# Hybrid Gated DeltaNet and RWKV-7 block with routed mixture of experts

A Trainium2 kernel in raw Bass, and a series of changes to it. Each change is traced through the code, then its result is given.

The kernel normalises 256 tokens, projects them panel by panel, runs a gated delta rule and an RWKV-style recurrence, merges both branches and adds a routed expert layer. Each engine has its own instruction stream, and counted semaphores alone order them. The sync engine loads weight panels into three slots of `ring`, TensorE accumulates two 256-column halves per unit in one of the `HB = 6` PSUM banks, and ScalarE and VectorE empty the banks. The projection loop makes two trips of 18 units, and `mm_ready` counts finished units for both the panel loads and the readers. Later stages reuse `scr`, `arena` and the eight banks, with sums of squares, `Sqrt`, reciprocal and `spread` matmuls carrying the per-head normalisations.

## The inputs

The reference program's inputs, by name, type and shape:

~~~text
x: float32 [1, 256, 1024]
norm_mix: float32 [1, 1024]
w_in: float32 [1, 1024, 9488]
gdn_conv: float32 [1, 4, 3072]
gdn_A_log: float32 [1, 8]
gdn_dt_bias: float32 [1, 8]
gdn_norm: float32 [1, 128]
rwkv_mu: float32 [1, 3328]
rwkv_w0: float32 [1, 1024]
rwkv_w2: float32 [1, 64, 1024]
rwkv_a0: float32 [1, 1024]
rwkv_a2: float32 [1, 64, 1024]
rwkv_g2: float32 [1, 128, 1024]
rwkv_k_k: float32 [1, 1024]
rwkv_k_a: float32 [1, 1024]
rwkv_r_k: float32 [1, 16, 64]
rwkv_ln_w: float32 [1, 1024]
rwkv_ln_b: float32 [1, 1024]
proj_a: float32 [1, 1024, 1024]
proj_b: float32 [1, 1024, 1024]
w_out: float32 [1, 1024, 1024]
norm_ffn: float32 [1, 1024]
router_w: float32 [1, 1024, 32]
router_b: float32 [1, 32]
w_gate_up: float32 [1, 32, 1024, 2048]
b_gate_up: float32 [1, 32, 2048]
w_down: float32 [1, 32, 1024, 1024]
b_down: float32 [1, 32, 1024]
norm_final: float32 [1024]
~~~

## The kernel

This version passes the check below. Parts that the changes do not touch are left out, as marked.

~~~python
from contextlib import ExitStack
from math import exp
import numpy as np
import concourse.bass as bass
from concourse import mybir
F32 = mybir.dt.float32
I32 = mybir.dt.int32
U32 = mybir.dt.uint32
U8 = mybir.dt.uint8
ALU = mybir.AluOpType
ACT = mybir.ActivationFunctionType
AX = mybir.AxisListType
P = 128
T = 256
NT = T // P
D = 1024
KT = D // P
HEADS = 8
NE = 32
SLOTS = 64
PANEL = 512
EPS = 1e-6
GN_EPS = 64e-5
DECAY = exp(-0.5)
GLU_ALPHA, GLU_LIMIT = 1.702, 7.0
C_Q, C_K, C_V, C_Z, C_B, C_A = 0, 1024, 2048, 3072, 4096, 4104
C_R, C_RK, C_RV, C_LORA, C_GA, C_GB = 4112, 5136, 6160, 7184, 7440, 8464
K_ID, K_ONE, K_BLK, K_INC, K_STR, K_M4, K_SEL, K_IOTA, K_COL, K_UNI, K_DUO = 0, 128, 256, 384, 512, 640, 1152, 2176, 2304, 2320, 2336
K_N = 2368
LEVELS = 7
ROWS_A = 8 + 4 * 24
PB = 128
(P_MU, P_A0, P_KK, P_KA, P_RK, P_LNW, P_LNB, P_NF, P_GN) = (PB + r for r in (0, 26, 34, 42, 50, 58, 66, 74, 82))
ROWS_B = 83
# ... lines 35 to 54 left out
    c[:, K_COL + 8:K_COL + 16] = [b * slots if b * slots < T else 1e9 for b in range(8)]
    m = np.zeros((P, LEVELS - 1, 2, P), np.float32)
    for lv in range(LEVELS - 1):
        b = 1 << lv
        low = ((t[:, None] // (2 * b)) == (t[None] // (2 * b))) & ((t[:, None] // b) % 2 == 1) & ((t[None] // b) % 2 == 0)
        m[:, lv, 0], m[:, lv, 1] = low, low.T
    return c, m.reshape(P, -1)
def hybrid_block(nc, A, slots=SLOTS):
    ctx = ExitStack()
    with ctx:
        def sb(name, shape, dt=F32):
            return ctx.enter_context(nc.sbuf_tensor(name, shape, dt))
        sems = {}
        def S(name):
            if name not in sems:
                sems[name] = ctx.enter_context(nc.semaphore(name))
            return sems[name]
        cst = sb("cst", [P, K_N])
        msk = sb("msk", [P, (LEVELS - 1) * 2 * P], U8)
        lvl = sb("lvl", [P, 2 * P], U8)
        par = sb("par", [P, 2 * P])
        omm = sb("omm", [P, 26])
        omka = sb("omka", [P, 8])
        small = sb("small", [P, 256])
        lora = sb("lora", [P, 2, T])
        x = sb("x", [P, NT, D])
        ring = sb("ring", [P, 6 * 2048])
        scr = sb("scr", [P, 6 * 2048])
        arena = sb("arena", [P, 11 * 2048])
        passes = sb("passes", [1, 1], I32)
        ps = ctx.enter_context(nc.psum_tensor("ps", [P, 8, 512], F32))
        rows = scr[0:8, 10240:10240 + 6 * T].rearrange("p (w t) -> p w t", w=6)
        R = [arena[:, 2048 * r:2048 * (r + 1)] for r in range(11)]
        W3 = [r.rearrange("p (m t) -> p m t", m=8) for r in R]
        W4 = [r.rearrange("p (c m t) -> p c m t", c=2, m=8) for r in R]
        def C(k, n=P, rows_=P):
            return cst[0:rows_, k:k + n]
        ident, ones, blk = C(K_ID), C(K_ONE), C(K_BLK)
        incl, strict = C(K_INC), C(K_STR)
        def col(j):
            return cst[:, K_COL + j:K_COL + j + 1]
        def uni(h):
            return cst[:, K_UNI + 7 - h:K_UNI + 15 - h]
        def duo(m):
            return cst[:, K_DUO + 14 - 2 * m:K_DUO + 30 - 2 * m]
        def spread(m, duos=False):
            return cst[64:80, K_SEL + P * m:K_SEL + P * (m + 1)] if duos else cst[0:8, K_SEL + P * m:K_SEL + P * (m + 1)]
        def cols8(j, n=T, k=8):
            return par[:, j:j + k].unsqueeze(2).broadcast_to([P, k, n])
        panel = [ring[:, s * 4096:(s + 1) * 4096].rearrange("p (k c) -> p k c", k=KT) for s in range(3)]
        hT = W3[0]
        KQ = arena[:, 2048:6144].rearrange("p (h c w t) -> p h c w t", h=8, c=2, w=2)
        AR = arena[:, 2048:6144].rearrange("p (m c w t) -> p m c w t", m=8, c=2, w=2)
        BK = arena[:, 6144:10240].rearrange("p (m c w t) -> p m c w t", m=8, c=2, w=2)
        MM = scr[:, 0:8192].rearrange("p (u w t) -> p u w t", u=16, w=4)
        TI = scr[:, 8192:10240].rearrange("p (u t) -> p u t", u=16)
        TI2 = scr[:, 8192:10240]
        GN2 = scr[0:8, 0:512]
        ON = R[1][0:8, 0:T]
        RN, RV = R[1][64:80, 0:T], R[0][64:80, 0:T]
        QDt = R[4][:, 0:1024]
        TT = scr[:, 10240:12288].rearrange("p (u t) -> p u t", u=16)
        Ep = scr[:, 0:2064].rearrange("p (m c t) -> p m c t", m=8, c=2)
        En = scr[:, 2064:4112].rearrange("p (m c t) -> p m c t", m=8, c=2)
        AA, T1, SQ = (scr[:, 4112 + 2048 * n:6160 + 2048 * n] for n in range(3))
        LS = ring[:, 4096:8192]
# ... lines 121 to 154 left out
        def gu_slot(s):
            return ring[:, s * 2048:(s + 1) * 2048] if s < 6 else scr[:, (s - 6) * 2048:(s - 5) * 2048]
        def dn_slot(s):
            return scr[:, (s + 2) * 2048:(s + 3) * 2048].rearrange("p (k c) -> p k c", k=2)
# ... lines 159 to 161 left out
        HB = 6
        @block.sync
        def _(sp):
            def load(dst, src, sem):
                sp.dma_start(dst, src).then_inc(S(sem), 16)
# ... lines 167 to 181 left out
            with sp.Fori(0, 2) as i:
                for j in range(9):
                    sp.wait_ge(S("mm_ready"), 18 * i + (MM0 + 2 * j - 2))
                    load(panel[(1 + j) % 3], w_in[:, :, bass.ds(512 * i + first[j], PANEL)], f"panel_in{(1 + j) % 3}")
            sp.wait_ge(S("mm_ready"), MM0 + 2 + 2 * 16)
            load(LS[0:64, 0:1024], A["rwkv_w2"].rearrange("l r c -> (l r) c"), "panel_in1")
            load(LS[64:128, 0:1024], A["rwkv_a2"].rearrange("l r c -> (l r) c"), "panel_in1")
            load(LS[:, 1024:2048], A["rwkv_g2"].rearrange("l r c -> (l r) c"), "panel_in1")
            load(LS[0:1, 2048:3072], A["rwkv_w0"], "panel_in1")
            def gate_up(it, e, s):
                sp.wait_ge(S("gu_used"), 8 * it + (s + 1))
                load(gu_slot(s), w_gu[:, bass.ds(8 * e + s, 1), :].rearrange("p k c -> p (k c)"), f"gu_in{s}")
            def down(it, e, s):
                sp.wait_ge(S("dn_used"), 4 * it + (s + 1))
                load(dn_slot(s), w_dn[:, bass.ds(8 * e + 2 * s, 2), :], f"dn_in{s}")
            def biases(it, e):
                sp.wait_ge(S("brow_used"), it + 1)
                for n in range(2):
                    load(brow[n], b_gu[bass.ds(e, 1), 1024 * n:1024 * (n + 1)], "brow_in")
            for q in range(6):
                sp.wait_ge(*[(S("mm_ready"), MM0 + 36), (S("mm_ready"), MM0 + 38), (S("gg_ready"), 4),
                             (S("pj_ready"), 2), (S("pj_ready"), 4), (S("pj_ready"), 6)][q])
                load(panel[(20 + q) % 3], w_proj[q // 2][:, :, PANEL * (q % 2):PANEL * (q % 2 + 1)], f"panel_in{(20 + q) % 3}")
# ... lines 205 to 218 left out
            def expert(it, e):
                for s in range(8):
                    gate_up(it, e, s)
                biases(it, e)
                for s in range(4):
                    down(it, e, s)
# ... lines 225 to 236 left out
        def _(pe):
# ... lines 238 to 242 left out
            tr(ps[:, 6, 0:ROWS_A], R[7][0:ROWS_A, 0:P], cst[0:ROWS_A, 0:ROWS_A])
            tr(ps[:, 6, P:P + ROWS_B], R[7][0:ROWS_B, P:2 * P], cst[0:ROWS_B, 0:ROWS_B]).then_inc(S("par_T"), 1)
            pe.wait_ge(S("xs_ready"), 2)
            xs = R[10].rearrange("p (c d) -> p c d", c=2)
            for k in range(KT):
                for c in range(NT):
                    ins = tr(ps[:, k // 2, 256 * (k % 2) + P * c:256 * (k % 2) + P * (c + 1)], xs[:, c, P * k:P * (k + 1)], ident)
            ins.then_inc(S("xT_ready"), 1)
            pe.wait_ge(S("hT_ready"), 1)
            pe.wait_ge(S("panel_in0"), 32)
            for f, (c0, w) in enumerate(((256, 8), (264, 8))):
                for k in range(KT):
                    ins = mm(ps[0:8, 0, T * f:T * (f + 1)], panel[0][:, k, c0:c0 + w], hT[:, k, :], start=k == 0, stop=k == KT - 1)
            ins.then_inc(S("mm_ready"), 1)
            for f in range(2):
                for k in range(KT):
                    ins = mm(ps[:, 1, T * f:T * (f + 1)], panel[0][:, k, P * f:P * (f + 1)], hT[:, k, :], start=k == 0, stop=k == KT - 1)
            ins.then_inc(S("mm_ready"), 1)
            with pe.Fori(0, 2) as i:
                for u in range(18):
                    j, half = u // 2, u % 2
                    if half == 0:
                        pe.wait_ge(S(f"panel_in{(1 + j) % 3}"), 48 * i + 16 * (j // 3 + (3 if (1 + j) % 3 == 0 else 1)))
                    pe.wait_ge(S("act_first"), 18 * i + (u - 3) if u >= 4 else (13 + u) * i + 2)
                    pe.wait_ge(S("dve_free"), 14 * i + (min(u - 6, 13) + 3 if u >= 6 else min(u + 1, 2)))
                    for f in range(2):
                        for k in range(KT):
                            ins = mm(ps[:, (2 + u) % HB, T * f:T * (f + 1)],
                                     panel[(1 + j) % 3][:, k, P * (2 * half + f):P * (2 * half + f + 1)], hT[:, k, :],
                                     start=k == 0, stop=k == KT - 1)
                    ins.then_inc(S("mm_ready"), 1)
            pe.wait_ge(S("act_first"), 38)
            pe.wait_ge(S("dve_free"), 30)
            for u in range(8):
                pe.wait_ge(S("gsq_ready"), u + 1)
                for f in range(2):
                    h, w = 2 * (u // 2) + f, u % 2
                    ins = mm(ps[0:8, (7, 5)[w], 0:T], uni(h), scr[:, 512 * u + T * f:512 * u + T * (f + 1)],
                             start=h == 0, stop=h == HEADS - 1)
            ins.then_inc(S("norm_sums"), 1)
            pe.wait_ge(S("gate_row"), 5)
            for w in range(4):
                for c in range(NT):
                    ins = tr(ps[:, 6, 8 * (2 * w + c):8 * (2 * w + c) + 8], rows[0:8, w, P * c:P * (c + 1)], cst[0:8, 0:8])
            ins.then_inc(S("tb_ready"), 1)
            pe.wait_ge(S("conv_done"), 12)
            for w in range(4):
                for q in range(4):
                    ins = tr(ps[:, w, P * q:P * (q + 1)], W3[4][:, 4 * (w % 2) + q, P * (w // 2):P * (w // 2 + 1)], ident)
                ins.then_inc(S("vT_ready"), 1)
            pe.wait_ge(S("norm_inverse"), 1)
            for h in range(HEADS):
                if h >= 2:
                    pe.wait_ge(S("norm_used"), h - 1)
                mm(ps[:, 4 + h % 2, :], spread(h), GN2, start=True, stop=True).then_inc(S("norm_spread"), 1)
            pe.wait_ge(S("vT_read"), 4)
            pe.wait_ge(S("norm_used"), 8)
            for h in range(HEADS):
                b = 2 * (h % 2)
# ... lines 302 to 307 left out
            def inverse(v):
                WS = R[9] if v else R[0]
# ... lines 310 to 385 left out
            for u in range(4):
                c, n = u // 2, u % 2
                b = (0, 1, 4, 5)[u]
                mm(ps[:, b, :], lora[0:64, 0, P * c:P * (c + 1)], LS[0:64, 512 * n:512 * (n + 1)], start=True, stop=False)
                mm(ps[:, b, :], cst[0:1, K_ONE:K_ONE + P], LS[0:1, 2048 + 512 * n:2560 + 512 * n], start=False, stop=True).then_inc(S("rz_ready"), 1)
            pe.wait_ge(S("norm_inverse"), 2)
            for h in range(HEADS):
# ... lines 393 to 395 left out
            for m in range(8):
                b = (2, 3, 6, 7)[m // 2]
                pe.wait_ge(S("norm_used"), m // 2 + 9)
                ins = mm(ps[:, b, T * (m % 2):T * (m % 2 + 1)], LS[64:128, P * m:P * (m + 1)], lora[64:128, 0, :], start=True, stop=True)
                if m % 2:
                    ins.then_inc(S("raa_ready"), 1)
            SG = R[0].rearrange("p (c d) -> p c d", c=2)
# ... lines 403 to 415 left out
            for m in range(8):
                ins = mm(ps[:, (3, 6, 7, 2)[m // 2], T * (m % 2):T * (m % 2 + 1)], spread(m, True), RN, start=True, stop=True)
                if m % 2:
                    ins.then_inc(S("norm_spread"), 1)
            pe.wait_ge(S("norm_used"), 16)
            pe.wait_ge(S("rrk_ready"), 1)
            for q in range(4):
                mm(ps[:, (2, 3, 6, 7)[q], :], blk, SQ[:, 512 * q:512 * (q + 1)], start=True, stop=True).then_inc(S("rbn_ready"), 1)
            V = R[0].rearrange("p (c d) -> p c d", c=2)
            for hf in range(2):
# ... lines 426 to 449 left out
                YS, KB = R[9][:, 0:512], R[9][:, 1024:2048]
                SS = R[9][:, 512:768]
# ... lines 452 to 499 left out
                ins = mm(ps[64:80, 0, 0:T], duo(m), R[0][:, T * m:T * (m + 1)], start=m == 0, stop=m == 7)
            ins.then_inc(S("norm_sums"), 1)
            pe.wait_ge(S("rmu_read"), 4)
            for m in range(8):
                ins = mm(ps[:, 4 + m // 2, T * (m % 2):T * (m % 2 + 1)], LS[:, 1024 + P * m:1024 + P * (m + 1)], lora[:, 1, :], start=True, stop=True)
                if m % 2:
                    ins.then_inc(S("gg_ready"), 1)
            pe.wait_ge(S("norm_inverse"), 4)
            for m in range(8):
                ins = mm(ps[:, m // 2, T * (m % 2):T * (m % 2 + 1)], spread(m, True), RV, start=True, stop=True)
                if m % 2:
                    ins.then_inc(S("norm_spread"), 1)
            pe.wait_ge(S("norm_used"), 12)
            pe.wait_ge(S("norm_used"), 20)
            for u in range(8):
                q = u // 2
                if u == 4:
                    pe.wait_ge(S("yb_ready"), 1)
                if u % 2 == 0:
                    pe.wait_ge(S(f"panel_in{(20 + q) % 3}"), (16 * 7, 16 * 9, 16 * 11, 16 * 8)[q])
                src = W3[5] if u < 4 else W3[10]
                for f in range(2):
                    for k in range(KT):
                        ins = mm(ps[:, u, T * f:T * (f + 1)], panel[(20 + q) % 3][:, k, P * (2 * (u % 2) + f):P * (2 * (u % 2) + f + 1)],
                                 src[:, k, :], start=k == 0, stop=k == KT - 1)
                ins.then_inc(S("pj_ready"), 1)
            pe.wait_ge(S("merged"), 1)
            for n in range(2):
                pe.wait_ge(S(f"panel_in{(24 + n) % 3}"), (16 * 10, 16 * 12)[n])
                for c in range(NT):
                    for k in range(KT):
# ... lines 531 to 556 left out
            for c in range(NT):
                for n in range(2):
                    mm(ps[:, 2 * c + n, :], gT[:, P * c:P * (c + 1)], bdn[:, 512 * n:512 * (n + 1)], start=True, stop=False, skip_group_check=True)
            def scatter(par_, banks=range(4), last=False):
                for bank in banks:
                    c, n = bank // 2, bank % 2
                    ins = mm(ps[:, bank, :], PgT[:, par_, c, :], ysb[:, par_, 512 * n:512 * (n + 1)], start=False, stop=last, skip_group_check=True)
                return ins
            def gather(half):
                for k in range(4):
                    for c in range(NT):
                        kk = 4 * half + k
                        ins = mm(ps[:, 7, P * k:P * (k + 1)], H2[:, c, P * kk:P * (kk + 1)], Psel[:, c, :], start=c == 0, stop=c == NT - 1)
                ins.then_inc(S("xg_ready"), 1)
            def expert(it, pair, par_, q):
# ... lines 572 to 589 left out
                pe.wait_ge(S("sel_made"), pair + 2)
                pe.wait_ge(S("pt_copied") if q == 0 else S("xg_copied"), pair + 1 if q == 0 else it + 2)
                gather(q)
                pe.wait_ge(S("y_copied"), it + 1)
# ... lines 594 to 619 left out
            pe.wait_ge(S("y_copied"), NE * n + 1)
            scatter(1, last=True).then_inc(S("sum_ready"), 1)
        @block.scalar
        def _(act):
            af = nc.scalar.activation
            act.wait_ge(S("x_in"), 16)
            for c in range(NT):
                ins = af(R[9][:, D * c:D * (c + 1)], x[:, c, :], ACT.Square, accum_out=ss[:, c:c + 1])
            ins.then_inc(S("act_step"), 1)
            act.wait_ge(S("act_step"), 1)
            act.wait_ge(S("cst_in"), 16)
            af(rstd, ss, ACT.Sqrt, scale=1.0 / D, bias=col(0)).then_inc(S("ss_ready"), 1)
            act.wait_ge(S("mm_ready"), MM0 + 1)
            af(rows[0:8, 5, :], ps[0:8, 0, T:2 * T], ACT.Copy).then_inc(S("act_first"), 1)
            act.wait_ge(S("mm_ready"), MM0 + 2)
            act.wait_ge(S("par_ready"), 1)
            af(lora[:, 0, :], ps[:, 1, 0:T], ACT.Copy, scale=omm[:, 24:25])
            af(lora[:, 1, :], ps[:, 1, T:2 * T], ACT.Copy, scale=omm[:, 25:26]).then_inc(S("act_first"), 1)
            act.wait_ge(S("dve_free"), 1)
            af(rows[:, 1, :], rows[:, 4, :], ACT.Sigmoid).then_inc(S("gate_row"), 1)
            act.wait_ge(S("row_in"), 32)
            act.wait_ge(S("gate_row"), 2)
            af(negA, alog, ACT.Exp)
            af(rows[:, 3, :], rows[:, 3, :], ACT.Exp).then_inc(S("act_step"), 1)
            act.wait_ge(S("act_step"), 2)
            af(rows[:, 3, :], rows[:, 3, :], ACT.Ln, bias=cst[0:8, K_COL + 3:K_COL + 4]).then_inc(S("gate_row"), 1)
            act.wait_ge(S("gate_row"), 4)
            af(rows[:, 2, :], rows[:, 0, :], ACT.Exp)
            af(rows[:, 3, :], rows[:, 3, :], ACT.Exp).then_inc(S("gate_row"), 1)
            with act.Fori(0, 2) as i:
                for u in range(18):
                    j, half = u // 2, u % 2
                    b = (2 + u) % HB
                    act.wait_ge(S("mm_ready"), 18 * i + (MM0 + 3 + u))
                    if u < 6:
                        if u:
                            act.wait_ge(S("conv_done"), 6 * i + u)
                        for f in range(2):
                            ins = af(R[3][:, T * f:T * (f + 1)], ps[:, b, T * f:T * (f + 1)], ACT.Copy,
                                     scale=par[:, bass.ds(4 * i + (8 + 24 * 3 + 8 * j + 2 * half + f), 1)])
                        ins.then_inc(S("act_first"), 1)
                        act.wait_ge(S("dve_free"), 14 * i + (u + 3))
                        af(R[3][:, 512:1024], R[3][:, 0:512], ACT.Sigmoid).then_inc(S("act_sig"), 1)
                    elif u < 8:
                        if u == 6:
                            act.wait_ge(S("conv_done"), 6 * i + 6)
                        af(R[3][:, 1024 + 512 * half:1536 + 512 * half], ps[:, b, :], ACT.Sigmoid).then_inc(S("act_first"), 1)
                    elif u < 14:
                        for f in range(2):
                            t = 8 * (j - 4) + 2 * half + f
                            ins = af(R[4 + j][:, bass.ds(1024 * i + T * (2 * half + f), T)], ps[:, b, T * f:T * (f + 1)], ACT.Copy,
                                     scale=omm[:, bass.ds(4 * i + t, 1)])
                        ins.then_inc(S("act_first"), 1)
                    else:
                        af(R[6 + (j - 7)][:, bass.ds(1024 * i + 512 * half, 512)], ps[:, b, :], ACT.Sigmoid).then_inc(S("act_first"), 1)
            act.wait_ge(S("dve_free"), 2)
            af(lora[0:64, 0, :], lora[0:64, 0, :], ACT.Tanh)
            af(lora[:, 1, :], lora[:, 1, :], ACT.Sigmoid).then_inc(S("lora_act"), 1)
            act.wait_ge(S("msk_read"), 1)
            act.wait_ge(S("conv_done"), 12)
            for u in range(8):
                af(scr[:, 512 * u:512 * (u + 1)].rearrange("p (h c t) -> p h c t", h=2, c=2), KQ[:, 2 * (u // 2):2 * (u // 2) + 2, :, u % 2, :],
                   ACT.Square).then_inc(S("gsq_ready"), 1)
            act.wait_ge(S("norm_sums"), 1)
            af(GN2[:, 0:T], ps[0:8, 7, 0:T], ACT.Sqrt, bias=cst[0:8, K_COL:K_COL + 1])
            af(GN2[:, T:2 * T], ps[0:8, 5, 0:T], ACT.Sqrt, scale=float(P), bias=cst[0:8, K_COL + 1:K_COL + 2]).then_inc(S("norm_roots"), 1)
            for w in range(4):
                act.wait_ge(S("vT_ready"), w + 1)
                af(R[3][:, 1024 * (w // 2) + 512 * (w % 2):1024 * (w // 2) + 512 * (w % 2) + 512], ps[:, w, :], ACT.Copy).then_inc(S("vT_read"), 1)
            for h in range(HEADS):
                o = 1024 * (h % 2)
                DM, EG = TI2[:, o:o + 256], TI2[:, o + 768:o + 896]
                act.wait_ge(S("gd_ready"), h + 1)
                af(DM, DM, ACT.Exp)
                af(EG, ps[:, 2 * (h % 2), P:2 * P], ACT.Exp).then_inc(S("ge_ready"), 1)
            def inverse(v):
                WS = R[9] if v else R[0]
                act.wait_ge(*[(S("head_done"), 8), (S("prep_done"), 2), (S("rot_ready"), 1)][v])
                if v == 1:
                    act.wait_ge(S("rbn_ready"), 4)
                af(TI, ident.unsqueeze(1).broadcast_to([P, 16, P]), ACT.Copy).then_inc(S("ti_ready"), 1)
                with act.Fori(0, LEVELS - 2) as l:
                    for g in range(4):
                        act.wait_ge(S("w_ready"), 4 * l + (24 * v + g + 1))
                        af(WS[:, 512 * g:512 * (g + 1)], ps[:, g, :], ACT.Copy).then_inc(S("w_copied"), 1)
                for g in range(4):
                    act.wait_ge(S("w_ready"), 24 * v + 4 * (LEVELS - 2) + g + 1)
                    af(WS[64:P, 512 * g:512 * (g + 1)].rearrange("p (u t) -> p u t", u=4)[:, :, 0:64],
                       ps[64:P, g, 0:T].rearrange("p (u t) -> p u t", u=4), ACT.Copy).then_inc(S("w_copied"), 1)
            inverse(0)
            U = scr[:, 8192:10240]
            two = lambda r: r.rearrange("p (b c) -> p b c", b=2)
            act.wait_ge(S("gu0_ready"), 1)
            af(two(U[:, 0:1024]), ps[:, 0:2, :], ACT.Copy).then_inc(S("gu0_copied"), 1)
            act.wait_ge(S("gs1_ready"), 1)
            af(two(R[4][:, 1024:2048]), ps[:, 4:6, :], ACT.Copy).then_inc(S("gs1_copied"), 1)
            act.wait_ge(S("gu1_ready"), 1)
            af(two(U[:, 1024:2048]), ps[:, 2:4, :], ACT.Copy).then_inc(S("gu1_copied"), 1)
            for q in range(4):
                act.wait_ge(S("got_ready"), q + 1)
                af(R[1][:, 512 * q:512 * (q + 1)], ps[:, (0, 1, 4, 5)[q], :], ACT.Square).then_inc(S("osq_ready"), 1)
            act.wait_ge(S("norm_sums"), 2)
            af(ON, ps[0:8, 2, 0:T], ACT.Sqrt, scale=1.0 / P, bias=cst[0:8, K_COL:K_COL + 1]).then_inc(S("norm_roots"), 1)
            for u in range(4):
                act.wait_ge(S("rz_ready"), u + 1)
                af(R[0][:, 512 * u:512 * (u + 1)], ps[:, (0, 1, 4, 5)[u], :], ACT.Sigmoid).then_inc(S("rz_read"), 1)
            for m in range(8):
                act.wait_ge(S("raa_ready"), m // 2 + 1)
                af(AA[:, T * m:T * (m + 1)], ps[:, (2, 3, 6, 7)[m // 2], T * (m % 2):T * (m % 2 + 1)], ACT.Sigmoid,
                   bias=par[:, P_A0 + m:P_A0 + m + 1]).then_inc(S("raa_read"), 1)
            act.wait_ge(S("norm_sums"), 3)
            af(RN, ps[64:80, 2, 0:T], ACT.Sqrt, bias=cst[64:80, K_COL:K_COL + 1]).then_inc(S("norm_roots"), 1)
            act.wait_ge(S("rcc_ready"), 1)
            af(Ep[:, :, :, 0], cc.rearrange("p (m c) -> p m c", m=8), ACT.Exp)
# ... lines 734 to 741 left out
            for hf in range(2):
                if hf == 0:
                    for w in range(4):
                        act.wait_ge(S("rv_ready"), w + 1)
                        af(R[0][:, 1024 * (w // 2) + 512 * (w % 2):1024 * (w // 2) + 512 * (w % 2) + 512], ps[:, (6, 7, 2, 3)[w], :], ACT.Copy).then_inc(S("rv_read"), 1)
                inverse(1 + hf)
                for c in range(NT):
                    act.wait_ge(S("ry_ready"), 2 * hf + c + 1)
                    if c == 0:
                        af(R[9][:, 0:512], ps[:, 0, :], ACT.Copy).then_inc(S("ry_copied"), 1)
                    else:
                        pair = R[9][:, 0:512].rearrange("p (m w v) -> p m w v", m=4, w=2)
# ... lines 754 to 756 left out
                    act.wait_ge(S("ru_ready"), 2 * hf + c + 1)
                    af(scr[:, 8192 + 512 * c:8704 + 512 * c], ps[:, (1, 6)[c], :], ACT.Copy, scale=-1.0).then_inc(S("ru_copied"), 1)
                act.wait_ge(S("rot_ready"), hf + 1)
                af(two(R[10][:, 1024 * hf:1024 * (hf + 1)]), ps[:, 2:4, :], ACT.Copy).then_inc(S("rot_read"), 1)
            for q in range(4):
                act.wait_ge(S("rmu_read"), q + 1)
                af(R[0][:, 512 * q:512 * (q + 1)], R[10][:, 512 * q:512 * (q + 1)], ACT.Square).then_inc(S("rvs_ready"), 1)
            act.wait_ge(S("norm_sums"), 4)
            af(RV, ps[64:80, 0, 0:T], ACT.Sqrt, scale=1.0 / 64, bias=cst[64:80, K_COL + 2:K_COL + 3]).then_inc(S("norm_roots"), 1)
            act.wait_ge(S("x1_ready"), 4)
            for c in range(NT):
                ins = af(R[1][:, D * c:D * (c + 1)], x[:, c, :], ACT.Square, accum_out=small[:, 128 + c:129 + c])
            ins.then_inc(S("act_step"), 1)
            act.wait_ge(S("act_step"), 3)
            af(small[:, 130:132], small[:, 128:130], ACT.Sqrt, scale=1.0 / D, bias=col(0)).then_inc(S("ms2_ready"), 1)
            act.wait_ge(S("top_ready"), 1)
            for c in range(NT):
                ins = af(tmp32[:, c, :], lg[:, c, :], ACT.Exp, bias=nmx[:, c:c + 1])
            ins.then_inc(S("lgexp_ready"), 1)
            def expert(it):
                act.wait_ge(S("glu_ready"), it + 1)
                af(sgm, glu, ACT.Sigmoid, scale=GLU_ALPHA).then_inc(S("sig_ready"), 1)
            act.wait_ge(S("passes_known"), 1)
            n = act.value_load(passes[0:1, 0:1], min_val=1, max_val=T // slots)
# ... lines 781 to 787 left out
            act.wait_ge(S("act_step"), 4)
            af(small[:, 134:136], small[:, 132:134], ACT.Sqrt, scale=1.0 / D, bias=col(0)).then_inc(S("ms3_ready"), 1)
        @block.vector
        def _(dve):
            V = nc.vector
            steps = [0]
            def then(ins):
                steps[0] += 1
                ins.then_inc(S("dve_step"), 1)
                dve.wait_ge(S("dve_step"), steps[0])
            def bc(ap, n, axis=2, shape=None):
                return ap.unsqueeze(axis).broadcast_to(shape)
            dve.wait_ge(S("ss_ready"), 1)
# ... lines 801 to 809 left out
            for k in range(KT):
                ins = V.tensor_scalar(hT[:, k, :], ps[:, k // 2, T * (k % 2):T * (k % 2 + 1)], par[:, k:k + 1], None, ALU.mult)
            ins.then_inc(S("hT_ready"), 1)
            dve.wait_ge(S("msk_in"), 16)
            V.tensor_copy(msk[:, :], scr[:, 0:(LEVELS - 1) * 2 * P]).then_inc(S("msk_read"), 1)
            dve.wait_ge(S("act_first"), 1)
            V.tensor_copy(rows[0:8, 4, :], ps[0:8, 0, 0:T]).then_inc(S("dve_free"), 1)
# ... lines 817 to 836 left out
            with dve.Fori(0, 2) as i:
                for u in range(14):
# ... lines 839 to 862 left out
                    else:
# ... lines 864 to 868 left out
                        ins.then_inc(S("dve_free"), 1)
            dve.wait_ge(S("norm_roots"), 1)
            V.reciprocal(GN2, GN2).then_inc(S("norm_inverse"), 1)
            for h in range(HEADS):
                dve.wait_ge(S("norm_spread"), h + 1)
                v = KQ[:, h, :, :, :].rearrange("p c w t -> p w c t")
                V.tensor_tensor(v, v, ps[:, 4 + h % 2, :].rearrange("p (w c t) -> p w c t", w=2, c=2), ALU.mult).then_inc(S("norm_used"), 1)
            dve.wait_ge(S("tb_ready"), 1)
            then(V.tensor_copy(small[:, 64:128], ps[:, 6, 0:64]))
# ... lines 878 to 881 left out
            def differences(h):
                dve.wait_ge(S("head_ready"), h + 1)
                for c in range(NT):
                    ins = V.tensor_scalar(work(h)[0][:, P * c:P * (c + 1)], ps[:, 2 * (h % 2), P * c:P * (c + 1)], tb[:, 0, c, h:h + 1], 0.0, ALU.subtract, ALU.min)
                ins.then_inc(S("gd_ready"), 1)
            differences(0)
            for h in range(HEADS):
                b = 2 * (h % 2)
                DM, DI, DS, EG = work(h)
# ... lines 891 to 934 left out
            X = R[0][:, 0:1024]
# ... lines 936 to 964 left out
            V.tensor_scalar(ncc, cc, -1.0, None, ALU.mult)
            V.tensor_tensor(dsc, dsv, ccv[:, :, 1], ALU.subtract).then_inc(S("rcc_ready"), 1)
            m4 = lambda r: r.rearrange("p (m c t) -> p m c t", m=8, c=2)
            dve.wait_ge(S("rsq_ready"), 1)
            V.tensor_tensor(m4(R[9]), m4(R[9]), BK[:, :, :, 1, :], ALU.mult).then_inc(S("rk_ready"), 1)
            dve.wait_ge(S("norm_roots"), 3)
            V.reciprocal(RN, RN).then_inc(S("norm_inverse"), 1)
            for q in range(4):
                o = T1[:, 512 * q:512 * (q + 1)]
                dve.wait_ge(S("norm_spread"), q + 13)
                V.tensor_tensor(o, ps[:, (3, 6, 7, 2)[q], :], o, ALU.mult).then_inc(S("norm_used"), 1)
            dve.wait_ge(S("norm_used"), 16)
            V.tensor_tensor(AA, T1, AA, ALU.mult).then_inc(S("rta_ready"), 1)
            dve.wait_ge(S("rta_ready"), 1)
# ... lines 979 to 1011 left out
            dve.wait_ge(S("rmu_read"), 4)
            dve.wait_ge(S("norm_roots"), 4)
            V.reciprocal(RV, RV).then_inc(S("norm_inverse"), 1)
            for m in range(8):
# ... lines 1016 to 1019 left out
                if m % 2:
                    ins.then_inc(S("norm_used"), 1)
            dve.wait_ge(S("norm_used"), 20)
            dve.wait_ge(S("r8_ready"), 1)
            then(V.tensor_tensor(R[10], R[10], R[8], ALU.add))
# ... lines 1025 to 1085 left out
            def choose():
                for q in range(2):
                    for c in range(NT):
                        s = slice(64 * q, 64 * q + 64)
                        V.tensor_scalar(Psel[:, c, s], iot[:, s], cur[:, q, c:c + 1], None, ALU.is_equal)
                        ins = V.tensor_scalar(Pgat[:, c, s], iot[:, s], cur[:, q, c:c + 1], cur[:, q, 2 + c:3 + c], ALU.is_equal, ALU.mult)
                ins.then_inc(S("sel_made"), 1)
# ... lines 1093 to 1098 left out
            v2 = lambda r: r.rearrange("p (b f) -> p b f", b=2)
            def take_tokens(halves_before, par_, half):
                k = slice(4 * half, 4 * half + 4)
                dve.wait_ge(S("xg_ready"), halves_before + 1)
                V.tensor_tensor(xgT[:, par_, k, :], ps[:, 7, :].rearrange("p (k s) -> p k s", k=4), nfeat[:, k, :], ALU.mult).then_inc(S("xg_copied"), 1)
# ... lines 1104 to 1129 left out
            with dve.Fori(0, n) as b:
                with dve.Fori(0, NE // 4) as i:
                    for w in range(4):
                        expert(NE * b + 4 * i + w, NE // 2 * b + 2 * i + w // 2, 4 * i + w, w // 2, w % 2)
                V.tensor_scalar(tab[:, :, 0:2], tab[:, :, 0:2], -float(slots), None, ALU.add).then_inc(S("pass_done"), 1)
                dve.wait_ge(S("pass_done"), b + 1)
            dve.wait_ge(S("sum_ready"), 1)
            V.tensor_tensor(x[:, :, :].rearrange("p c d -> p (c d)"), ps[:, 0:4, :].rearrange("p b c -> p (b c)"),
                            x[:, :, :].rearrange("p c d -> p (c d)"), ALU.add).then_inc(S("x2_ready"), 1)
            dve.wait_ge(S("ms3_ready"), 1)
            dve.wait_ge(S("nf_in"), 16)
            then(V.reciprocal(small[:, 134:136], small[:, 134:136]))
            for c in range(NT):
                ins = V.scalar_tensor_tensor(out=R[1][:, D * c:D * (c + 1)], in0=x[:, c, :], scalar=small[:, 134 + c:135 + c], in1=nfb,
                                             op0=ALU.mult, op1=ALU.mult)
            ins.then_inc(S("y_ready"), 1)
        @block.gpsimd
        def _(pool):
            G = nc.gpsimd
            pool.wait_ge(S("got_ready"), 4)
            G.tensor_tensor(T1.rearrange("p (m t) -> p m t", m=8), W3[9], cols8(P_KK), ALU.mult).then_inc(S("pool_step"), 1)
            pool.wait_ge(S("pool_step"), 1)
            G.tensor_tensor(SQ, T1, T1, ALU.mult).then_inc(S("rsq_ready"), 1)
            pool.wait_ge(S("norm_sums"), 3)
            pool.wait_ge(S("rk_ready"), 1)
            G.tensor_tensor(SQ, R[8], R[9], ALU.mult).then_inc(S("pool_step"), 1)
            pool.wait_ge(S("pool_step"), 2)
            G.tensor_tensor(SQ.rearrange("p (m t) -> p m t", m=8), SQ.rearrange("p (m t) -> p m t", m=8), cols8(P_RK), ALU.mult).then_inc(S("rrk_ready"), 1)
            pool.wait_ge(S("rexp_done"), 2)
            G.tensor_tensor(BK[:, 4:8, :, 1, :], R[9].rearrange("p (m c t) -> p m c t", m=8, c=2)[:, 4:8], En[:, 4:8], ALU.mult).then_inc(S("rbk_ready"), 1)
            eye = ident.unsqueeze(1).broadcast_to([P, 16, P])
            pool.wait_ge(S("rbn_ready"), 4)
            G.tensor_copy(TT, eye).then_inc(S("tt_ready"), 1)
            pool.wait_ge(S("rbn_read"), 4)
            G.tensor_tensor(W3[8], W3[8], cols8(P_LNB), ALU.add).then_inc(S("r8_ready"), 1)
            pool.wait_ge(S("rot_ready"), 1)
            G.tensor_copy(TT, eye).then_inc(S("tt_ready"), 1)
_NAMES = ["x", "norm_mix", "w_in", "gdn_conv", "gdn_A_log", "gdn_dt_bias", "gdn_norm", "rwkv_mu", "rwkv_w0", "rwkv_w2", "rwkv_a0",
          "rwkv_a2", "rwkv_g2", "rwkv_k_k", "rwkv_k_a", "rwkv_r_k", "rwkv_ln_w", "rwkv_ln_b", "proj_a", "proj_b", "w_out", "norm_ffn",
          "router_w", "router_b", "w_gate_up", "b_gate_up", "w_down", "b_down", "norm_final"]
def kernel(**inputs):
# ... lines 1171 to 1180 left out
    for full, a in arrays.items():
        aps[full[3:]] = nc.dram_tensor(full, a.shape, _mybir.dt.from_np(a.dtype), kind="ExternalInput").ap()
    aps["out"] = nc.dram_tensor("out_0", (1, T, D), F32, kind="ExternalOutput").ap()
# ... lines 1184 to 1187 left out
~~~

## The check

Each version is built for the chip and then run in the instruction-level simulator with its race detector on. The run must end, and the outputs must be finite and agree with the reference within bounds. A version can fail by a data race (a PSUM bank conflict among them), a semaphore race, a deadlock, NaN or inf, wrong values, a read of memory that it has not written, or a refusal by the build. The simulator fills memory that was never written with NaN and refuses most reads of bytes that still belong to an earlier tile.

## Change 1, to the kernel above

~~~diff
--- before.py
+++ after.py
@@ -682,7 +682,7 @@
                    ACT.Square).then_inc(S("gsq_ready"), 1)
             act.wait_ge(S("norm_sums"), 1)
             af(GN2[:, 0:T], ps[0:8, 7, 0:T], ACT.Sqrt, bias=cst[0:8, K_COL:K_COL + 1])
-            af(GN2[:, T:2 * T], ps[0:8, 5, 0:T], ACT.Sqrt, scale=float(P), bias=cst[0:8, K_COL + 1:K_COL + 2]).then_inc(S("norm_roots"), 1)
+            af(GN2[:, T:2 * T], ps[0:8, 7, T:2 * T], ACT.Sqrt, scale=float(P), bias=cst[0:8, K_COL + 1:K_COL + 2]).then_inc(S("norm_roots"), 1)
             for w in range(4):
                 act.wait_ge(S("vT_ready"), w + 1)
                 af(R[3][:, 1024 * (w // 2) + 512 * (w % 2):1024 * (w // 2) + 512 * (w % 2) + 512], ps[:, w, :], ACT.Copy).then_inc(S("vT_read"), 1)
~~~

The second ScalarE Sqrt into `GN2` now takes its input from `ps[0:8, 7, T:2 * T]` instead of `ps[0:8, 5, 0:T]`. Two things are to be checked: whether `ps[0:8, 7, T:2 * T]` holds the complete `w == 1` sums of squares once `norm_sums` reaches 1, and whether bank 5, where TensorE's `w == 1` matmuls put their output, needs no reader before `spread(h)` overwrites it.

TensorE's loop over `u` sets `w = u % 2` and writes `ps[0:8, (7, 5)[w], 0:T]`: bank 7, columns 0 to 255, for `w == 0`, and bank 5, columns 0 to 255, for `w == 1`. The last of these matmuls raises `norm_sums`, and matmuls complete in program order, so both sums are complete at count 1, each in its own bank.

The changed `Sqrt` reads bank 7, columns 256 to 511. TensorE's earlier outputs are the transposes in banks 0 to 3 and 6, the two matmul groups in banks 0 and 1, and the projection units in banks `(2 + u) % HB`, which are 0 to 5. The columns being read hold nothing written.

Bank 5 is overwritten by `mm(ps[:, 4 + h % 2, :], spread(h), GN2, start=True, stop=True)` at `h = 1`. That matmul waits for `norm_inverse`, which follows the `Sqrt`, so nothing collides there; the `w == 1` sums are merely lost unread. The read of unwritten PSUM in the `Sqrt` comes first.

Verdict: it reads memory that it has not written, or goes out of bounds.

Result: the version read memory that it had not written, or went out of bounds.

~~~text
RuntimeError: Attempt to read data for psum tensor ps (id: 1) accessed memory that's uninitialized
~~~

## Change 2, to the kernel above

This one passes the check and is taken as given; a later change starts from it.

~~~diff
--- before.py
+++ after.py
@@ -4,6 +4,7 @@
 import concourse.bass as bass
 from concourse import mybir
 F32 = mybir.dt.float32
+F32R = mybir.dt.float32r
 I32 = mybir.dt.int32
 U32 = mybir.dt.uint32
 U8 = mybir.dt.uint8
~~~

## Change 3, on top of change 2

~~~diff
--- before.py
+++ after.py
@@ -65,6 +65,10 @@
     with ctx:
         def sb(name, shape, dt=F32):
             return ctx.enter_context(nc.sbuf_tensor(name, shape, dt))
+        def both_types(name, shape):
+            with nc.sbuf_tensor(name + "_r", shape, F32R) as rounded:
+                pass
+            return sb(name, shape), rounded
         sems = {}
         def S(name):
             if name not in sems:
@@ -79,8 +83,8 @@
         small = sb("small", [P, 256])
         lora = sb("lora", [P, 2, T])
         x = sb("x", [P, NT, D])
-        ring = sb("ring", [P, 6 * 2048])
-        scr = sb("scr", [P, 6 * 2048])
+        ring, ring_r = both_types("ring", [P, 6 * 2048])
+        scr, scr_r = both_types("scr", [P, 6 * 2048])
         arena = sb("arena", [P, 11 * 2048])
         passes = sb("passes", [1, 1], I32)
         ps = ctx.enter_context(nc.psum_tensor("ps", [P, 8, 512], F32))
@@ -104,6 +108,9 @@
             return par[:, j:j + k].unsqueeze(2).broadcast_to([P, k, n])
         panel = [ring[:, s * 4096:(s + 1) * 4096].rearrange("p (k c) -> p k c", k=KT) for s in range(3)]
         hT = W3[0]
+        high = [scr_r[:, 2048 * n:2048 * (n + 1)].rearrange("p (k c) -> p k c", k=KT) for n in range(3)]
+        hTh, hTl = (scr_r[:, 6144 + 2048 * n:8192 + 2048 * n].rearrange("p (k t) -> p k t", k=KT) for n in range(2))
+        panel_r = [ring_r[:, s * 4096:(s + 1) * 4096].rearrange("p (k c) -> p k c", k=KT) for s in range(3)]
         KQ = arena[:, 2048:6144].rearrange("p (h c w t) -> p h c w t", h=8, c=2, w=2)
         AR = arena[:, 2048:6144].rearrange("p (m c w t) -> p m c w t", m=8, c=2, w=2)
         BK = arena[:, 6144:10240].rearrange("p (m c w t) -> p m c w t", m=8, c=2, w=2)
@@ -262,15 +269,16 @@
             with pe.Fori(0, 2) as i:
                 for u in range(18):
                     j, half = u // 2, u % 2
-                    if half == 0:
-                        pe.wait_ge(S(f"panel_in{(1 + j) % 3}"), 48 * i + 16 * (j // 3 + (3 if (1 + j) % 3 == 0 else 1)))
+                    pe.wait_ge(S("low_ready"), 18 * i + (u + 1))
                     pe.wait_ge(S("act_first"), 18 * i + (u - 3) if u >= 4 else (13 + u) * i + 2)
                     pe.wait_ge(S("dve_free"), 14 * i + (min(u - 6, 13) + 3 if u >= 6 else min(u + 1, 2)))
                     for f in range(2):
                         for k in range(KT):
-                            ins = mm(ps[:, (2 + u) % HB, T * f:T * (f + 1)],
-                                     panel[(1 + j) % 3][:, k, P * (2 * half + f):P * (2 * half + f + 1)], hT[:, k, :],
-                                     start=k == 0, stop=k == KT - 1)
+                            out = ps[:, (2 + u) % HB, T * f:T * (f + 1)]
+                            wh, wl = high[u % 3][:, k, P * f:P * (f + 1)], panel_r[(1 + j) % 3][:, k, P * (2 * half + f):P * (2 * half + f + 1)]
+                            mm(out, wh, hTh[:, k, :], start=k == 0, stop=False)
+                            mm(out, wh, hTl[:, k, :], start=False, stop=False)
+                            ins = mm(out, wl, hTh[:, k, :], start=False, stop=k == KT - 1)
                     ins.then_inc(S("mm_ready"), 1)
             pe.wait_ge(S("act_first"), 38)
             pe.wait_ge(S("dve_free"), 30)
@@ -630,8 +638,19 @@
             act.wait_ge(S("act_step"), 1)
             act.wait_ge(S("cst_in"), 16)
             af(rstd, ss, ACT.Sqrt, scale=1.0 / D, bias=col(0)).then_inc(S("ss_ready"), 1)
+            act.wait_ge(S("hT_ready"), 1)
+            af(hTh, hT, ACT.Copy).then_inc(S("hTh_ready"), 1)
+            act.wait_ge(S("msk_read"), 1)
+            def take_high(i, u):
+                j, half = u // 2, u % 2
+                if half == 0:
+                    act.wait_ge(S(f"panel_in{(1 + j) % 3}"), 48 * i + 16 * (j // 3 + (3 if (1 + j) % 3 == 0 else 1)))
+                act.wait_ge(S("mm_ready"), 18 * i + (MM0 + u))
+                af(high[u % 3], panel[(1 + j) % 3][:, :, 256 * half:256 * half + 256], ACT.Copy).then_inc(S("high_ready"), 1)
+            take_high(0, 0)
             act.wait_ge(S("mm_ready"), MM0 + 1)
             af(rows[0:8, 5, :], ps[0:8, 0, T:2 * T], ACT.Copy).then_inc(S("act_first"), 1)
+            take_high(0, 1)
             act.wait_ge(S("mm_ready"), MM0 + 2)
             act.wait_ge(S("par_ready"), 1)
             af(lora[:, 0, :], ps[:, 1, 0:T], ACT.Copy, scale=omm[:, 24:25])
@@ -649,6 +668,11 @@
             af(rows[:, 3, :], rows[:, 3, :], ACT.Exp).then_inc(S("gate_row"), 1)
             with act.Fori(0, 2) as i:
                 for u in range(18):
+                    if 6 <= u < 16:
+                        take_high(i, u + 2)
+                    elif u >= 16:
+                        with act.If(i < 1):
+                            take_high(i + 1, u - 16)
                     j, half = u // 2, u % 2
                     b = (2 + u) % HB
                     act.wait_ge(S("mm_ready"), 18 * i + (MM0 + 3 + u))
@@ -659,6 +683,7 @@
                             ins = af(R[3][:, T * f:T * (f + 1)], ps[:, b, T * f:T * (f + 1)], ACT.Copy,
                                      scale=par[:, bass.ds(4 * i + (8 + 24 * 3 + 8 * j + 2 * half + f), 1)])
                         ins.then_inc(S("act_first"), 1)
+                        take_high(i, u + 2)
                         act.wait_ge(S("dve_free"), 14 * i + (u + 3))
                         af(R[3][:, 512:1024], R[3][:, 0:512], ACT.Sigmoid).then_inc(S("act_sig"), 1)
                     elif u < 8:
@@ -676,7 +701,6 @@
             act.wait_ge(S("dve_free"), 2)
             af(lora[0:64, 0, :], lora[0:64, 0, :], ACT.Tanh)
             af(lora[:, 1, :], lora[:, 1, :], ACT.Sigmoid).then_inc(S("lora_act"), 1)
-            act.wait_ge(S("msk_read"), 1)
             act.wait_ge(S("conv_done"), 12)
             for u in range(8):
                 af(scr[:, 512 * u:512 * (u + 1)].rearrange("p (h c t) -> p h c t", h=2, c=2), KQ[:, 2 * (u // 2):2 * (u // 2) + 2, :, u % 2, :],
@@ -1147,6 +1171,14 @@
         @block.gpsimd
         def _(pool):
             G = nc.gpsimd
+            pool.wait_ge(S("hTh_ready"), 1)
+            G.tensor_tensor(hTl, hT, hTh.bitcast(F32), ALU.subtract).then_inc(S("hTl_ready"), 1)
+            with pool.Fori(0, 2) as i:
+                for u in range(18):
+                    j, half = u // 2, u % 2
+                    pool.wait_ge(S("high_ready"), 18 * i + (u + 1))
+                    w, low = (r[(1 + j) % 3][:, :, 256 * half:256 * half + 256] for r in (panel, panel_r))
+                    G.tensor_tensor(low, w, high[u % 3].bitcast(F32), ALU.subtract).then_inc(S("low_ready"), 1)
             pool.wait_ge(S("got_ready"), 4)
             G.tensor_tensor(T1.rearrange("p (m t) -> p m t", m=8), W3[9], cols8(P_KK), ALU.mult).then_inc(S("pool_step"), 1)
             pool.wait_ge(S("pool_step"), 1)
~~~

The projection loop's fp32 matmuls become three float32r matmuls on high and low parts, which ScalarE and GpSimd write into `scr_r` and `ring_r`. Two things are to be checked: whether every TensorE read of `hTl` is ordered after GpSimd's write of it by the `low_ready` wait, and whether each `high[u % 3]` and panel half is rewritten only after its last reader has finished.

GpSimd issues the subtraction into `hTl` first, then 36 subtractions into panel halves, each raising `low_ready`. TensorE waits for `18 * i + (u + 1)` before every unit, hence for 1 before its first. By the Trainium skill's GPSIMD page a core starts its share of an instruction after finishing its share of the one before, and an instruction completes when all eight cores are done. The first `low_ready` therefore follows the whole of `hTl`.

Unit `u` raises `mm_ready` to `MM0 + 3 + 18 * i + u`. `take_high(i, u)` waits for `MM0 + 18 * i + u`, the count of unit `u - 3`, the previous user of `high[u % 3]`; 18 is a multiple of 3, so the second trip keeps the rotation. GpSimd read that slot before the unit's `low_ready`.

GpSimd overwrites a panel half only after `high_ready` shows that ScalarE has read it. Panel `j`'s load waits for `MM0 + 18 * i + 2 * j - 2`, the count of unit `2 * j - 5`, the second half of panel `j - 3` in the same slot. Every reader has finished by then.

Verdict: it passes the check.

Result: the version passed the check.

## Change 4, on top of change 3

~~~diff
--- before.py
+++ after.py
@@ -266,10 +266,12 @@
                 for k in range(KT):
                     ins = mm(ps[:, 1, T * f:T * (f + 1)], panel[0][:, k, P * f:P * (f + 1)], hT[:, k, :], start=k == 0, stop=k == KT - 1)
             ins.then_inc(S("mm_ready"), 1)
+            pe.wait_ge(S("hTl_ready"), 1)
             with pe.Fori(0, 2) as i:
                 for u in range(18):
                     j, half = u // 2, u % 2
-                    pe.wait_ge(S("low_ready"), 18 * i + (u + 1))
+                    if half == 0:
+                        pe.wait_ge(S(f"panel_in{(1 + j) % 3}"), 48 * i + 16 * (j // 3 + (3 if (1 + j) % 3 == 0 else 1)))
                     pe.wait_ge(S("act_first"), 18 * i + (u - 3) if u >= 4 else (13 + u) * i + 2)
                     pe.wait_ge(S("dve_free"), 14 * i + (min(u - 6, 13) + 3 if u >= 6 else min(u + 1, 2)))
                     for f in range(2):
~~~

In TensorE's projection loop the per-unit `low_ready` wait is replaced by a per-panel `panel_in` wait, and one `hTl_ready` wait is added before the loop. Two things are to be checked: whether ScalarE's write of `high[u % 3]` is ordered before unit `u`'s matmuls, and whether GpSimd's in-place subtraction into `panel_r` is ordered before the matmuls that read `wl`.

In the first trip units 0 and 1 wait for `act_first` at 2. ScalarE's two increments before its loop come after `take_high(0, 0)` and `take_high(0, 1)`, and its queue is strict FIFO by the Trainium skill's PSUM page, so `high[0]` and `high[1]` are written. Unit 2 also waits for `act_first` at 2, while `take_high(0, 2)` stands behind the third increment, so its `high[2]` is unordered. That fault lies two units into the loop.

GpSimd writes `panel_r[1][:, :, 0:256]` for unit 0 after `high_ready` reaches 1, and signals it with `low_ready`, for which TensorE no longer waits. TensorE's last waits before unit 0 are `hTl_ready` at 1, `panel_in1` at 16, `act_first` at 2 and `dve_free` at 1. The first covers only the subtraction that precedes GpSimd's loop, the second only the load of the panel, and neither ScalarE nor VectorE waits for `low_ready`.

The third matmul of unit 0, at `f = 0` and `k = 0`, reads `wl` from columns 0 to 127 of that half. GpSimd's in-place write of the same bytes is unordered against it, and this read comes before unit 2's.

Verdict: it fails with a data race.

Result: the version failed with a data race.

~~~text
RaceCondition: Single-core race (core 0)
READ(ring_r) without proper synchronization with prior op WRITE(ring_r) which is Pool instruction #7, but this READ is only synchronized with Pool instructions through #6.
Prior Instruction I-5614 :  PL TensorTensor wait:S[high_ready]>=R[Pool_tmp_5611] out=[dt.float32r@ring_r_set+4096:[[12288, 128], [512, 8], [1, 256]]] in=[dt.float32@ring_set+4096:[[12288, 128], [512, 8], [1, 256]], dt.float32@scr_r_set:[[12288, 128], [1, 2048]]] op=AluOpType.subtract  update:S[low_ready]++1
Current Instruction I-574 :  PE Matmult out=[dt.float32@ps_set+1024:[[4096, 128], [1, 256]]] in=[dt.float32r@scr_r_set+6144:[[12288, 128], [1, 256]], dt.float32r@ring_r_set+4096:[[12288, 128], [1, 128]]] start_tensor_calc=False stop_tensor_calc=False tile_size=(128, 128) tile_position=(0, 0) 
~~~
